# A change to a kernel

A Trainium2 kernel in raw Bass. Each change is traced through the code before it is run; then its result is given, and at the end why.

## The inputs

From the reference program:

~~~python
D_MODEL = 1024
BATCH = 1
SEQ = 256
DEPTH = 2
MEM_LEN = 256
EPS = 1e-6
GLA_HEADS = 4
GLA_DV = 96
GLA_DK = 48
GLA_QK = GLA_HEADS * GLA_DK
GLA_WIDTH = GLA_HEADS * GLA_DV
GLA_GATE_RANK = 16
GLA_TAU = 16.0
GLA_CHUNK = 64
CONV_WIDTH = 256
CONV_K = 3
MLA_HEADS = 6
MLA_NOPE = 64
MLA_ROPE = 32
MLA_V = 64
MLA_Q_RANK = 256
MLA_KV_RANK = 256
MLA_WIDTH = MLA_HEADS * MLA_V
ROPE_BASE = 10000.0
Q_BLOCK = 128
D_MIX = GLA_WIDTH + CONV_WIDTH + MLA_WIDTH
MEM_HEADS = 4
MEM_HEAD_DIM = 128
MEM_INNER = MEM_HEADS * MEM_HEAD_DIM
IN_SPLITS = (GLA_QK, GLA_QK, GLA_WIDTH, GLA_GATE_RANK, GLA_WIDTH,
             CONV_WIDTH, CONV_WIDTH, CONV_WIDTH, CONV_WIDTH,
             MLA_Q_RANK, MLA_KV_RANK, MLA_ROPE, MLA_WIDTH)
IN_WIDTH = sum(IN_SPLITS)
N_A_LAYERS = DEPTH // 2
N_B_LAYERS = DEPTH - N_A_LAYERS
D_FF = 2816
RMS_EPS = 1e-6
S5_GROUP_CH = 16
S5_GROUPS = D_MODEL // S5_GROUP_CH
S5_STATE = 64
DT_MIN = 0.001
DT_MAX = 0.1
N_HEADS = 16
HEAD_DIM = D_MODEL // N_HEADS
def setup_inputs(seed=0):
    out = dict(first_inputs(seed))
    for name, value in second_inputs(seed + 1).items():
        if name != "x":
            out[name + "_2"] = value
    return out
def setup_inputs(seed=0):
    import zlib
    import numpy as np
    out = dict(_drawn_inputs(seed))
    spreads = {}
    factors = {'gla_b_gate': 8.0,
     'gla_norm': 4.701,
     'mla_q_norm': 8.0,
     'mla_kv_norm': 8.0,
     'norm_xattn': 8.0,
     'norm_mem': 8.0,
     'ffn1_norm_2': 4.89,
     'mix_norm_2': 6.037,
     'ffn2_norm_2': 5.372,
     's5_a_re_2': 64.0,
     's5_a_im_2': 2.713,
     's5_log_dt_2': 2.806,
     's5_b_re_2': 3.773,
     's5_b_im_2': 3.841,
     's5_c_re_2': 3.835,
     's5_c_im_2': 3.807,
     'kv_norm_2': 8.0,
     'k_norm_cmp_2': 31.417,
     'k_norm_slc_2': 8.0,
     'k_norm_win_2': 8.0,
     'cmp_pos_k_2': 8.0,
     'q_norm_2': 8.0,
     'cmp_pos_v_2': 8.0}
    for name, (base, spread) in spreads.items():
        noise = np.random.default_rng([zlib.crc32(name.encode()), seed]).standard_normal(out[name].shape)
        drawn = base * np.exp(spread * noise) if base else spread * noise
        out[name] = __import__('jax').numpy.asarray(drawn.astype(out[name].dtype))
    for name, factor in factors.items():
        out[name] = (out[name] * factor).astype(out[name].dtype)
    return out
~~~

## The kernel

This version passes the check below. Parts that the changes do not touch are left out, as marked.

~~~python
import math
from contextlib import ExitStack
import numpy as np
import concourse.bass as bass
from concourse import mybir
F32 = mybir.dt.float32
F32R = mybir.dt.float32r
I32 = mybir.dt.int32
U8 = mybir.dt.uint8
ALU = mybir.AluOpType
ACT = mybir.ActivationFunctionType
AX = mybir.AxisListType
P = 128
SEQ, D, DEPTH = 256, 1024, 2
T = SEQ // P
KT = D // P
EPS = 1e-6
NEG = -1e30
GLA_H, GLA_DV, GLA_DK, GLA_RANK, GLA_TAU, CHUNK = 4, 96, 48, 16, 16.0, 64
GLA_QK, GLA_W = GLA_H * GLA_DK, GLA_H * GLA_DV
CW = 256
# ... lines 22 to 39 left out
NH, HD, NKV = 16, 64, 4
QPK = NH // NKV
CMP_LEN, CMP_STRIDE, CMP_HID = 32, 16, 128
# ... lines 43 to 48 stand in the diff
MAGIC = 12582912.0
GAINS = (["norm_mem0", "norm_mem1", "norm_mix0", "norm_mix1", "norm_xattn0", "norm_xattn1",
          "ffn1_norm0", "ffn1_norm1", "mix_norm0", "mix_norm1", "ffn2_norm0", "ffn2_norm1",
          "kv_norm", "d_skip"])
# ... lines 53 to 59 left out
def bc(ap, axis, n):
    a = [list(x) for x in ap.ap]
    a.insert(axis, [0, n])
    return bass.AP(tensor=ap.tensor, offset=ap.offset, ap=a)
# ... lines 64 to 66 left out
        self.final = False
# ... lines 68 to 70 left out
    def done(self, sem, *labels, frees=()):
        n = self.count[sem] = self.count.get(sem, 0) + 1
        for x in labels:
            assert x not in self.seen, x
            self.seen[x] = (sem, n)
        for bank in frees:
            self.new_frees.setdefault(bank, []).append((sem, n))
        return self.sems[sem], 1
    def when(self, label):
        if not self.final:
            return self.sems["weights_used"], 1
        sem, n = self.values[label]
        return self.sems[sem], n
# ... lines 84 to 87 left out
        self.final = True
def build(nc, book, d, out, bias_rows):
    ctx = ExitStack()
    done, when = book.done, book.when
    with ctx:
        def sb(name, shape, dt=F32):
# ... lines 94 to 108 left out
        rstd = sb("rstd", [P, 120])
        root_inv = sb("root_inv", [P, 120])
        soft = sb("soft", [P, 2, 2, 3, 2])
        arena = sb("arena", [P, ARENA])
        psum = ctx.enter_context(nc.psum_tensor("psum", [P, 8, 512], F32))
        gcol = {}
# ... lines 115 to 141 left out
        mix = area("mix", T, D)
# ... lines 143 to 156 left out
        bgate = area("bgate", GLA_QK)
        gnorm = area("gnorm", GLA_DV)
        wconv = area("wconv", 3, CW)
        wgate = area("wgate", GLA_QK)
        rope_cs = area("rope_cs", 2, T, 16)
        rope_t = area("rope_t", 4, T, 16)
        pos_i = area("pos_i", T)
        part = top[0]
        gz = area("gz", T, GLA_QK)
# ... lines 166 to 176 left out
        go = area("go", T, GLA_W, at=areas["gz"][0])
        gain_rows = area("gain_rows", P, at=areas["gexp"][0])
        cv = area("cv", 3, T, CW, at=areas["gexp"][0])
# ... lines 180 to 197 left out
        for e in ("pe", "act", "dve", "pool"):
            for s in ("setup", "lift", "norm", "acc", "gla", "conv", "mla", "softmax", "mem", "s5", "nsa", "cmp"):
                sem(f"{s}_{e}")
        loads = {}
# ... lines 202 to 208 stand in the diff
        chunks = {}
        def chunk(name, w, c0, n):
            kt = w.shape[0] // P
            per = min(kt, UNIT // n)
            first = len(units)
# ... lines 214 to 249 left out
        def hi_parts(act, upto):
            for u in range(conv_next["act"], min(upto, N_UNITS)):
                s = u % RING
                act.wait_ge(w_landed[s], 32 * (u // RING + 1))
                if u >= RING:
                    act.wait_ge(used, u - RING + 1)
                nc.scalar.activation(w_hi[:, s, 0:size(u)], w_raw[:, s, 0:size(u)], ACT.Copy).then_inc(hi_ready, 1)
            conv_next["act"] = max(upto, conv_next["act"])
        def lo_parts(dve, upto):
            for u in range(conv_next["dve"], min(upto, N_UNITS)):
                s = u % RING
                dve.wait_ge(hi_ready, u + 1)
                nc.vector.tensor_tensor(w_lo[:, s, 0:size(u)], w_raw[:, s, 0:size(u)],
                                        w_hi[:, s, 0:size(u)].bitcast(F32), ALU.subtract).then_inc(lo_ready, 1)
            conv_next["dve"] = max(upto, conv_next["dve"])
# ... lines 265 to 281 left out
        def pe_chunk(pe, name, x_first=0, lifted=None):
            first, n_units, n = chunks[name]
# ... lines 284 to 300 left out
        def chunk_end(name):
            return chunks[name][0] + chunks[name][1]
# ... lines 303 to 312 left out
        def act_lift(act, tag, n, g, first=0):
            for f in range(n // 2):
                act.wait_ge(*when(f"{tag}.turned{f}"))
                b = bank(f"{tag}.turn{f}")
                for c in range(2):
                    k = 2 * f + c
                    nc.scalar.activation(x_hi[:, first + k, :], b[:, c * SEQ:(c + 1) * SEQ], ACT.Copy,
                                         scale=(g[:, k:k + 1] if g is not None else 1.0)
                                         ).then_inc(*done("lift_act", f"{tag}.hi{k}"))
        def dve_lift(dve, tag, n, g, first=0):
            for f in range(n // 2):
                b = bank(f"{tag}.turn{f}")
                for c in range(2):
                    k = 2 * f + c
                    if c == 0:
                        dve.wait_ge(*when(f"{tag}.hi{k + 1}"))
                    lo = x_lo[:, first + k, :]
                    hi = x_hi[:, first + k, :].bitcast(F32)
                    pb = b[:, c * SEQ:(c + 1) * SEQ]
                    fr = (f"{tag}.turn{f}",) if c else ()
                    if g is not None:
                        ins = nc.vector.scalar_tensor_tensor(lo, pb, g[:, k:k + 1], hi, ALU.mult, ALU.subtract)
                    else:
                        ins = nc.vector.tensor_tensor(lo, pb, hi, ALU.subtract)
                    ins.then_inc(*done("lift_dve", f"{tag}.lo{k}", frees=fr))
# ... lines 338 to 396 left out
        def act_exp(act, tag, j, job):
            for i in range(2):
# ... lines 399 to 402 left out
                src = sm_x[:, j % 2, i, 0:nk] if job["bias"] is not None else bank(f"{tag}.s{j}")[:, i * SEQ:i * SEQ + nk]
# ... lines 404 to 427 left out
        def dve_scale(dve, tag, j, job):
# ... lines 429 to 432 left out
            if job["gate"] is not None:
                r2 = soft[:, j % 2, 1, 1, :]
                nc.vector.tensor_tensor(r2, r, job["gate"], ALU.mult).then_inc(*done("softmax_dve", f"{tag}.g{j}"))
# ... lines 436 to 502 left out
        def both(name):
            a, b = COL[name]
# ... lines 505 to 525 stand in the diff
            for r, name in enumerate(("q_norm", "k_norm_cmp", "k_norm_slc", "k_norm_win")):
# ... lines 527 to 550 stand in the diff
                pool.wait_ge(*when(label))
            step(nc.gpsimd.memset(ident[:], 0.0), "ident0")
# ... lines 553 to 578 left out
            pool_zero(pool, 0)
        def pool_zero(pool, l):
            if l:
                pool.wait_ge(*when(f"mla{l - 1}.sm.pv5"))
# ... lines 583 to 594 stand in the diff
            act.wait_ge(*when("gains"))
        def dve_rope_tables(dve):
# ... lines 597 to 599 left out
            dve.wait_ge(loads["positions"], 16)
# ... lines 601 to 616 left out
        def act_rope_tables(act):
# ... lines 618 to 624 stand in the diff
            pe_heads(pe, f"memk{l}", lambda t, i: mk_nat[:, t, i * P:(i + 1) * P], MEM_H, P, [f"memk{l}.nat1"])
        def pe_heads(pe, tag, src, n, width, ready):
# ... lines 627 to 635 left out
        def heads_out(eng, who, tag, dst, n, width, label, scale=None):
            for a in range(n // 2):
                eng.wait_ge(*when(f"{tag}.headed{a}"))
# ... lines 639 to 641 left out
                else:
# ... lines 643 to 653 stand in the diff
            else:
                hi_parts(act, chunks[f"memk{l}"][0] + RING)
            for name, dst, lab in ((f"memk{l}", mk_nat, "nat"), (f"memv{l}", mem_v, "val")):
                hi_parts(act, chunk_end(name) + RING - 1)
                act.wait_ge(used, chunk_end(name))
                for t in range(T):
                    nc.scalar.activation(dst[:, t, :], bank(f"{name}.t{t}"), ACT.Copy, scale=rstd[:, t:t + 1]
                                         ).then_inc(*done("acc_act", f"{name}.{lab}{t}", frees=(f"{name}.t{t}",)))
# ... lines 662 to 672 stand in the diff
        def act_project(act, l, c):
            name = f"in{l}.{c}"
            n0, n = 512 * c, chunks[name][2]
            cuts = sorted({n0, n0 + n} | {x for r in SILU_COLS for x in r if n0 < x < n0 + n})
            hi_parts(act, chunk_end(name) + RING - 1)
            act.wait_ge(used, chunk_end(name))
# ... lines 679 to 687 left out
        def projected(l, c):
            n0 = 512 * c
            n = chunks[f"in{l}.{c}"][2]
            cuts = sorted({n0, n0 + n} | {x for r in SILU_COLS for x in r if n0 < x < n0 + n})
            return f"in{l}.{c}.out{T - 1}.{cuts[-2]}"
        def heads4(ap2, w):
            return ap2.rearrange("p (a k) -> p a k", a=GLA_H) if w else ap2
        def pe_gla_a(pe, l):
            pe.wait_ge(*when(projected(l, 1)))
# ... lines 697 to 704 left out
        def pe_gla_b(pe, l):
            pe.wait_ge(*when(f"gla{l}.glr_t"))
            pe.wait_ge(loads[f"layer{l}"], 64)
# ... lines 708 to 712 left out
        def dve_gla_b(dve, l):
            dve.wait_ge(*when(f"gla{l}.z"))
            dve.wait_ge(loads[f"layer{l}"], 64)
            z = bank(f"gla{l}.zb")[:, 0:T * GLA_QK].rearrange("p (t n) -> p t n", t=T)
            nc.vector.tensor_tensor(gz, z, bc(bgate, 1, T), ALU.add
                                    ).then_inc(*done("gla_dve", f"gla{l}.gz", frees=(f"gla{l}.zb",)))
            dve.wait_ge(*when(f"gla{l}.gz"))
            nc.vector.scalar_tensor_tensor(gm, gz, -1.0, gz, ALU.mult, ALU.min).then_inc(*done("gla_dve", f"gla{l}.abs"))
# ... lines 721 to 725 left out
        def dve_gla_c(dve, l):
            dve.wait_ge(*when(f"gla{l}.ln"))
            dve.wait_ge(*when(f"zero_am{l}"))
            nc.vector.scalar_tensor_tensor(gz, gz, 0.0, gm, ALU.min, ALU.subtract
                                           ).then_inc(*done("gla_dve", f"gla{l}.logs"))
            dve.wait_ge(*when(f"gla{l}.logs"))
            for t in range(T):
                nc.vector.tensor_copy(la[:, t, :, 0:GLA_DK], gz[:, t, :].rearrange("p (a k) -> p a k", a=GLA_H)
                                      ).then_inc(*done("gla_dve", f"gla{l}.la{t}"))
# ... lines 735 to 807 left out
        def pe_gla_e(pe, l):
# ... lines 809 to 815 left out
            pe.wait_ge(*when(f"gla{l}.ke2"))
# ... lines 817 to 823 left out
        def dve_gla_e(dve, l):
            for t in range(T):
                dve.wait_ge(*when(f"gla{l}.a{t}"))
                nc.vector.copy_predicated(am[:, t], bc(cum, 1, GLA_H).bitcast(I32),
                                          bank(f"gla{l}.ab{t}").rearrange("p (a k) -> p a k", a=GLA_H)
                                          ).then_inc(*done("gla_dve", f"gla{l}.am{t}", frees=(f"gla{l}.ab{t}",)))
# ... lines 830 to 833 left out
            for n in range(3):
# ... lines 835 to 837 left out
                for a in range(2):
                    for g in range(2):
# ... lines 840 to 844 left out
                        ins.then_inc(*done("gla_dve", f"gla{l}.s{n}" if last else f"gla{l}.s{n}.{a}{g}",
# ... lines 846 to 861 left out
        def act_gla_f(act, l):
            i = 24 + 8 * l
            for t in range(T):
                act.wait_ge(*when(f"gla{l}.o{t}"))
                nc.scalar.activation(go[:, t, :], bank(f"gla{l}.ob{t}")[:, 0:GLA_W], ACT.Copy
                                     ).then_inc(*done("gla_act", f"gla{l}.go{t}", frees=(f"gla{l}.ob{t}",)))
            act_root(act, f"gla{l}", i, 8)
        def dve_gla_f(dve, l):
            i = 24 + 8 * l
            dve.wait_ge(*when(f"gla{l}.go1"))
            nc.vector.tensor_tensor(gsq, go, go, ALU.mult).then_inc(*done("gla_dve", f"gla{l}.sq"))
            dve.wait_ge(*when(f"gla{l}.sq"))
            nc.vector.tensor_reduce(ssq[:, i:i + 8], gsq.rearrange("p t (a k) -> p (t a) k", a=GLA_H), AX.X, ALU.add
# ... lines 875 to 899 stand in the diff
            for t in range(T):
                o = psum[:, b, t * CW:(t + 1) * CW]
                for k in range(2):
                    s = 1 - k
                    last = nc.tensor.matmul(o, shift[:, s], cv[:, k, t], start=(k == 0), stop=(t == 0 and k == 1))
# ... lines 905 to 907 left out
            last.then_inc(*done("conv_pe", f"conv{l}.moved"))
        def dve_conv_b(dve, l):
            dve.wait_ge(*when(f"conv{l}.moved"))
            dve.wait_ge(*when(f"conv{l}.gate"))
            nc.vector.tensor_tensor(cv[:, 2], cv[:, 2], bank(f"conv{l}.b").rearrange("p (t n) -> p t n", t=T), ALU.add
                                    ).then_inc(*done("conv_dve", f"conv{l}.sum", frees=(f"conv{l}.b",)))
            dve.wait_ge(*when(f"conv{l}.sum"))
            nc.vector.tensor_tensor(mix[:, :, GLA_W:GLA_W + CW], cv[:, 2], both("cb"), ALU.mult
                                    ).then_inc(*done("conv_dve", f"conv{l}.mix"))
        def pe_mla_up(pe, l):
            for nm in ("cq", "ckv"):
                a = COL[nm][0]
                pe_lift(pe, f"mla{l}.{nm}", lambda t, k: proj[:, t, a + k * P:a + (k + 1) * P], 2,
                        lambda f: [projected(l, 4), projected(l, 5)])
            for c in range(2):
                pe_chunk(pe, f"uq{l}.{c}", lifted=None if c else f"mla{l}.cq")
            for c in range(2):
                pe_chunk(pe, f"ukv{l}.{c}", 2, lifted=None if c else f"mla{l}.ckv")
# ... lines 926 to 931 stand in the diff
            act.wait_ge(*when(f"mla{l}.rstd"))
            for c in range(2):
                name = f"uq{l}.{c}"
                hi_parts(act, chunk_end(name) + RING - 1)
                act.wait_ge(used, chunk_end(name))
# ... lines 937 to 940 left out
            for c in range(2):
                name = f"ukv{l}.{c}"
                hi_parts(act, chunk_end(name) + RING - 1)
                act.wait_ge(used, chunk_end(name))
# ... lines 945 to 950 left out
                                         ).then_inc(*done("acc_act", f"{name}.v{t}", frees=(f"{name}.t{t}",)))
# ... lines 952 to 960 stand in the diff
            def rotate(tag, x1, x2, shape, o1, o2, ready):
                for x in ready:
                    dve.wait_ge(*when(x))
                n = shape
# ... lines 965 to 1003 left out
        def dve_mla_out(dve, l):
            a = GLA_W + CW
            for t in range(T):
                dve.wait_ge(*when(f"mla{l}.sm.pv{3 * t + 2}"))
# ... lines 1008 to 1013 stand in the diff
            pe_gla_a(pe, l)
# ... lines 1015 to 1027 left out
            pe_lift(pe, f"mixo{l}", nat(mix), KT,
                    lambda f: [[f"gla{l}.mix"], [f"conv{l}.mix"], [f"mla{l}.mix1"], []][f])
# ... lines 1030 to 1037 stand in the diff
                act_project(act, l, c)
# ... lines 1039 to 1046 left out
            act_mla_up(act, l)
# ... lines 1048 to 1059 stand in the diff
            lo_parts(dve, chunk_end(f"in{l}.4"))
            dve_gla_c(dve, l)
# ... lines 1062 to 1077 stand in the diff
            banks = {}
            pe_lift(pe, f"memq{l}", nat(h), KT, h_ready(f"mixr{l}"))
            pe_chunk(pe, f"wq{l}.0", lifted=f"memq{l}")
            if l == DEPTH - 1:
# ... lines 1082 to 1096 left out
            pe.wait_ge(*when(f"mem{l}.olo1"))
# ... lines 1098 to 1105 stand in the diff
                act_s5_params(act)
            name = f"wq{l}.0"
            hi_parts(act, chunk_end(name) + RING - 1)
            act.wait_ge(used, chunk_end(name))
# ... lines 1110 to 1114 left out
            for t in range(T):
                act.wait_ge(*when(f"mem{l}.sm.pv{2 * t + 1}"))
                nc.scalar.activation(x_hi[:, 0:MEM_H, t * P:(t + 1) * P], bank(f"mem{l}.o{t}").rearrange("p (a k) -> p a k", a=MEM_H), ACT.Copy
# ... lines 1118 to 1125 stand in the diff
            lo_parts(dve, chunk_end(f"wq{l}.0") + RING - 1)
# ... lines 1127 to 1135 left out
        def dve_final(dve):
            dve_norm(dve, "final", 20)
            dve.wait_ge(*when("final.rstd"))
            dve.wait_ge(loads["final"], 16)
            for c in range(2):
                for t in range(T):
                    hv = h[:, t, 512 * c:512 * c + 512]
                    nc.vector.scalar_tensor_tensor(hv, hv, rstd[:, 20 + t:21 + t], nf[:, 512 * c:512 * c + 512], ALU.mult, ALU.mult
                                                   ).then_inc(*done("norm_dve", f"final.h{c}{t}"))
        FF_ACC = (2, 3, 4, 5)
        def ffn_rows(f):
            nm, l = ffn_w[f]
# ... lines 1148 to 1150 left out
        def sp_ffn(sp, f):
            w_in, w_out = ffn_rows(f)
            u0 = ffn_first[f]
            def step_in(u, s0, c):
                for k in range(4):
# ... lines 1156 to 1158 left out
                    for i in range(2):
                        src = w_in[(2 * k + i) * P:(2 * k + i + 1) * P, :].rearrange("p (x n) -> p x n", x=2)
                        sp.dma_start(w_raw[:, s, i * 512:(i + 1) * 512].rearrange("p (x n) -> p x n", x=2),
                                     src[:, :, bass.ds(c * FC, FC)]).then_inc(w_landed[s], 16)
# ... lines 1163 to 1177 left out
        def pe_ffn(pe, f):
# ... lines 1179 to 1186 left out
            def in_unit(u, s, k, first=False):
                pe.wait_ge(lo_ready, u + 1)
                for i in range(2):
                    kt = 2 * k + i
                    if first:
                        pe.wait_ge(*when(f"ffx{f}.lo{kt}"))
# ... lines 1193 to 1236 left out
                out_unit(u0 + 64 + k, (u0 + 64 + k) % RING, k, False, k == 1)
# ... lines 1238 to 1245 stand in the diff
                act.wait_ge(used, c * 6 + (u0 + 2) if not isinstance(c, int) or c else u0 + 4)
                if not isinstance(c, int) or c:
                    act.wait_ge(hid_done, c * 2 + 22 * f)
                elif f:
# ... lines 1250 to 1289 left out
            hi_parts(act, u0 + 66 + RING - 1)
# ... lines 1291 to 1298 stand in the diff
                dve.wait_ge(silu_done, c * 2 + (22 * f + 2))
                if not isinstance(c, int) or c:
                    dve.wait_ge(ftp_done, c + 11 * f)
                elif f:
# ... lines 1303 to 1357 left out
        bb_im = area("bb_im", KT, P)
# ... lines 1359 to 1369 left out
        nc_im = area("nc_im", KT, P)
# ... lines 1371 to 1382 left out
        def pool_s5_loads(pool):
            pool.wait_ge(*when("mla1.mix1"))
            for i, nm in enumerate(("s5_a_re", "s5_a_im")):
                pool.dma_start(s5_par[0:NJ, i, :], d[nm][0].rearrange("(j g) p -> j (g p)", g=2)).then_inc(loads["s5"], 16)
            pool.dma_start(s5_dt[0:NJ, 0:2], d["s5_log_dt"][0].rearrange("(j g) -> j g", g=2)).then_inc(loads["s5"], 16)
            pool.dma_start(rel_nat[0:NBUCKET, :], d["rel_bias"]).then_inc(loads["s5"], 16)
        def pool_s5(pool):
            pool.wait_ge(*when("final.h11"))
            for i, nm in enumerate(("s5_b_re", "s5_b_im")):
                for g in range(2):
                    pool.dma_start(b_nat[64 * g:64 * g + 64, i], d[nm][0].rearrange("(j g) p h -> g p j h", g=2)[g]
                                   ).then_inc(loads["s5b"], 16)
            for i, nm in enumerate(("s5_c_re", "s5_c_im")):
                pool.dma_start(c_nat[:, i], d[nm][0].rearrange("g h p -> (g h) p").rearrange("(t r) p -> r t p", r=P)
                               ).then_inc(loads["s5b"], 16)
# ... lines 1398 to 1412 left out
            pool.wait_ge(loads["s5b"], 96)
# ... lines 1414 to 1438 left out
            pool.dma_start(bias_rows, bc(bias_r[0:NH, 0:SKEW + 1], 1, P)).then_inc(loads["bias_out"], 16)
# ... lines 1440 to 1455 left out
        def act_turns(act, q):
            t = tables(q)
# ... lines 1458 to 1465 stand in the diff
                nc.scalar.activation(t[:, 0, j * SEQ:(j + 1) * SEQ], t_iota, ACT.Copy, scale=s5_sT[:, 1, 4 * q + j:4 * q + j + 1]
# ... lines 1467 to 1479 left out
        def act_s5_params(act):
            act.wait_ge(loads["s5"], 64)
# ... lines 1482 to 1642 left out
        def dve_negated(dve):
            for nm, o in (("c_re", nc_re), ("c_im", nc_im)):
                for f in range(2):
                    dve.wait_ge(*when(f"s5.c_re{f}" if nm == "c_re" else f"s5.{nm}t{f}"))
                    src = bank(f"s5.{nm}b{f}").rearrange("p (a k) -> p a k", a=4)
# ... lines 1648 to 1708 left out
        w2 = area("w2", 2, HD)
# ... lines 1710 to 1718 left out
        gate = area("gate", T, NH, 3)
# ... lines 1720 to 1734 left out
        def pool_kv(pool):
# ... lines 1736 to 1761 left out
            pool.dma_start(BT, shifted).then_inc(loads["bias_in"], 16)
        def sp_kv(sp):
            sp_units(sp, ffn_first[1] + 66, ffn_first[2])
        def pe_kv(pe):
# ... lines 1766 to 1777 left out
            pe.wait_ge(loads["nsa"], 96)
# ... lines 1779 to 1790 left out
            for x in range(2):
                pe.wait_ge(*when(f"cmp.src{x}1"))
# ... lines 1793 to 1817 left out
            b = take(pe, "T", "cmp.kb")
# ... lines 1819 to 1826 stand in the diff
            hi_parts(act, chunk_end("kv.0") + RING - 1)
            act.wait_ge(used, chunk_end("kv.0"))
            for t in range(T):
                nc.scalar.activation(sn[:, t].rearrange("p g (a x) -> p g a x", a=2),
                                     bc(bank(f"kv.0.t{t}").rearrange("p (g x) -> p g x", x=HD), 2, 2), ACT.Copy, scale=r(t)
                                     ).then_inc(*done("acc_act", f"kv.0.src{t}", frees=(f"kv.0.t{t}",)))
            def branch(c):
                hi_parts(act, chunk_end(f"kv.{c}") + RING - 1)
                act.wait_ge(used, chunk_end(f"kv.{c}"))
# ... lines 1836 to 1843 left out
            for s in range(2):
                for f in range(2):
# ... lines 1846 to 1848 left out
                    nc.scalar.activation(src2[HD:P, s, 2 * f:2 * f + 2, 0:SEQ - 1], b[HD:P, :, 1:SEQ], ACT.Copy
                                         ).then_inc(*done("cmp_act", f"cmp.src{s}{f}", frees=(f"cmp.sb{s}{f}",)))
# ... lines 1851 to 1881 left out
            act.wait_ge(*when("cmp.k.rstd"))
# ... lines 1883 to 1887 left out
            for i in range(2):
                r = slice(HD * i, HD * i + HD)
# ... lines 1890 to 1897 stand in the diff
            nc.vector.tensor_tensor(ksq, kn16[:, :, 0:HD], kn16[:, :, 0:HD], ALU.mult).then_inc(*done("nsa_dve", "nsa.ksq"))
# ... lines 1899 to 1902 left out
            dve.wait_ge(*when("nsa.k.rstd"))
# ... lines 1904 to 1909 left out
            for x in range(2):
                src = bank("cmp.ob")[:, P + x * HD:P + (x + 1) * HD]
# ... lines 1912 to 1931 left out
        def pe_nsa(pe):
# ... lines 1933 to 1972 left out
            pe.wait_ge(loads["bias_in"], 16)
            pe_attend(pe, "nsa.sm", jobs, pv)
            pe.wait_ge(*when("nsa.lo11"))
# ... lines 1976 to 1983 stand in the diff
                hi_parts(act, chunk_end(f"qg.{c}") + RING - 1)
                act.wait_ge(used, chunk_end(f"qg.{c}"))
                for t in range(T):
                    r = rstd[:, RI_QN + t:RI_QN + t + 1]
# ... lines 1988 to 1991 left out
                    else:
                        nc.scalar.activation(gate[:, t], b[:, 0:3 * NH].rearrange("p (a x) -> p a x", x=3), ACT.Sigmoid, scale=r
                                             ).then_inc(*done("nsa_act", f"nsa.gate{t}", frees=(f"qg.{c}.t{t}",)))
# ... lines 1995 to 2005 left out
            for t in range(T):
                act.wait_ge(*when(f"nsa.sm.pv{16 * t + 15}"))
                for x in range(2):
                    nc.scalar.activation(x_hi[:, 4 * x:4 * x + 4, t * P:(t + 1) * P],
                                         bank(f"nsa.o{t}{x}").rearrange("p (a k) -> p a k", a=4), ACT.Copy
# ... lines 2011 to 2018 stand in the diff
            for t in range(T):
# ... lines 2020 to 2027 left out
            dve.wait_ge(*when("nsa.q.rstd"))
# ... lines 2029 to 2032 left out
            dve.wait_ge(loads["bias_in"], 16)
            dve.wait_ge(*when("nsa.xc0"))
            dve.wait_ge(*when("nsa.late"))
            for t in range(T):
                n = n_blocks(t)
                x = xc[:, t, :, 0:n]
                first = SEQ - P * (t + 1) + CMP_LEN - 1
# ... lines 2040 to 2046 left out
                nc.vector.tensor_tensor(x, x, bc(cm[:, 2 * t], 2, n), ALU.subtract).then_inc(*done("cmp_dve", f"cmp.sub{t}"))
# ... lines 2048 to 2071 left out
        only = book.upto
        def sp_units(sp, first, last):
            for u in range(first, last):
                src, per, n = units[u]
                s = u % RING
                if u >= RING:
                    sp.wait_ge(hi_ready, u - RING + 1)
                    sp.wait_ge(lo_ready, u - RING + 1)
                for i in range(2):
                    half = slice(i * per // 2, (i + 1) * per // 2)
                    sp.dma_start(w_raw[:, s, 0:per * n].rearrange("p (c n) -> p c n", c=per)[:, half], src[:, half]
                                 ).then_inc(w_landed[s], 16)
# ... lines 2084 to 2091 stand in the diff
            sp.wait_ge(*when("mixo1.turned3"))
            sp.dma_start(nf, rows(d["norm_final"])).then_inc(loads["final"], 16)
            sp_units(sp, chunks["out1.0"][0] + RING, ffn_first[0])
# ... lines 2095 to 2106 left out
            sp.wait_ge(*when({0: "final.h11", 1: "ff0.h11", 2: "s5.h11", 3: "ff1.h11", 4: "nsar.h11", 5: "ff3.h11"}[only]))
            sp.dma_start(out[0].rearrange("(t p) n -> p t n", p=P), h[:, :, :]).then_inc(loads["out"], 16)
            sp.wait_ge(loads["out"], 16)
# ... lines 2110 to 2116 stand in the diff
                pool_kv(pool)
        @block.tensor
# ... lines 2119 to 2179 left out
    book.areas = areas
    book.end()
def kernel(**inputs):
    import concourse.bacc as _bacc
    from concourse.bass_utils import run_bass_kernel_spmd as _run
    book = Book()
    book.upto = 5
# ... lines 2187 to 2199 left out
~~~

## The check

Each version is built for the chip and then run in the instruction-level simulator with its race detector on. The run must end, and the outputs must be finite and agree with the reference within bounds. A version can fail by a data race, a semaphore race, a deadlock, NaN or inf, wrong values, a read of memory that it has not written, or a refusal by the build. The simulator fills memory that was never written with NaN and refuses most reads of bytes that still belong to an earlier tile.

## Change 1, to the kernel above

~~~diff
--- before.py
+++ after.py
@@ -43,6 +43,7 @@
 NCMP = (SEQ - CMP_LEN) // CMP_STRIDE + 1
 NBUCKET, MAXDIST = 32, 128
 ARENA = 25792
+GAIN_LOADS = 20
 SKEW = P + SEQ
 RING = 6
 UNIT = 1024
@@ -202,7 +203,7 @@
         def load_sem(name):
             loads[name] = sem(f"load_{name}")
             return loads[name]
-        for nm in ("x", "gains", "first", "positions", "final", "layer0", "layer1", "out", "s5", "s5b", "nsa", "bias_out", "bias_in"):
+        for nm in ("x", "h", "gains", "positions", "final", "layer0", "layer1", "out", "s5", "s5b", "nsa", "bias_out", "bias_in"):
             load_sem(nm)
         book.start(sems)
         units = []
@@ -505,21 +506,22 @@
             return proj[:, :, a:b]
         def sp_setup(sp):
             sp.dma_start(mix[:, :, :], d["mem"][0].rearrange("(t p) n -> p t n", p=P)).then_inc(loads["x"], 16)
-            sp.dma_start(h[:, :, :], d["x"][0].rearrange("(t p) n -> p t n", p=P)).then_inc(loads["x"], 16)
+        def act_loads(act):
             n = [0]
             def gain_row(r, src, c=0):
-                k = src.shape[0] // P if len(src.shape) == 1 and src.shape[0] > 64 else 1
-                sp.dma_start(gain_rows[r:r + k, c:c + src.shape[0] // k], src.rearrange("(k p) -> k p", k=k)
-                             ).then_inc(loads["gains"], 16)
+                if src.shape[-1] >= P:
+                    src = src.rearrange("l (k p) -> (l k) p" if len(src.shape) == 2 else "(k p) -> k p", p=P)
+                else:
+                    src = src.rearrange("(k p) -> k p", k=1)
+                act.dma_start(gain_rows[r:r + src.shape[0], c:c + src.shape[1]], src).then_inc(loads["gains"], 16)
                 n[0] += 16
             for i, name in enumerate(GAINS):
                 if name == "kv_norm":
-                    src = d["kv_norm"]
+                    gain_row(i * KT, d["kv_norm"])
                 elif name == "d_skip":
-                    src = d["s5_d"][0].rearrange("g c -> (g c)")
-                else:
-                    src = d[name[:-1]][int(name[-1])]
-                gain_row(i * KT, src)
+                    gain_row(i * KT, d["s5_d"][0].rearrange("g c -> (g c)"))
+                elif name[-1] == "0":
+                    gain_row(i * KT, d[name[:-1]])
             for l in range(DEPTH):
                 gain_row(112 + 4 * l, d["mla_q_norm"][l])
                 gain_row(114 + 4 * l, d["mla_kv_norm"][l])
@@ -527,24 +529,24 @@
                 src = d[name][0] if name == "q_norm" else d[name]
                 gain_row(120 + r, src)
                 gain_row(120 + r, src, HD)
-            book.n_gains = n[0]
-            sp.dma_start(pos_i[:, :].bitcast(I32), d["positions"][0].rearrange("(t p) -> p t", p=P),
-                         allow_slow_non_contiguous=True
-                         ).then_inc(loads["positions"], 16)
-            sp_layer_rows(sp, 0)
+            assert n[0] == GAIN_LOADS * 16
+            act.dma_start(pos_i[:, :].bitcast(I32), d["positions"][0].rearrange("(t p) -> p t", p=P),
+                          allow_slow_non_contiguous=True
+                          ).then_inc(loads["positions"], 16)
+            layer_rows(act, 0)
         def rows(src):
             return bass.AP(tensor=src.tensor, offset=src.offset, ap=[[0, P]] + [list(x) for x in src.ap])
-        def sp_layer_rows(sp, l):
+        def layer_rows(eng, l):
             if l:
-                sp.wait_ge(*when("gla0.o_gain1"))
-                sp.wait_ge(*when("conv0.w2"))
-                sp.wait_ge(*when("gla0.z"))
-                sp.wait_ge(*when("gla0.gz"))
+                eng.wait_ge(*when("gla0.o_gain1"))
+                eng.wait_ge(*when("conv0.w2"))
+                eng.wait_ge(*when("gla0.z"))
+                eng.wait_ge(*when("gla0.gz"))
             s = loads[f"layer{l}"]
-            sp.dma_start(bgate[:, :], rows(d["gla_b_gate"][l])).then_inc(s, 16)
-            sp.dma_start(gnorm[:, :], rows(d["gla_norm"][l])).then_inc(s, 16)
-            sp.dma_start(wconv[:, :, :], rows(d["conv_w"][l])).then_inc(s, 16)
-            sp.dma_start(wgate[0:GLA_RANK, :], d["gla_w_gate"][l]).then_inc(s, 16)
+            eng.dma_start(bgate[:, :], rows(d["gla_b_gate"][l])).then_inc(s, 16)
+            eng.dma_start(gnorm[:, :], rows(d["gla_norm"][l])).then_inc(s, 16)
+            eng.dma_start(wconv[:, :, :], rows(d["conv_w"][l])).then_inc(s, 16)
+            eng.dma_start(wgate[0:GLA_RANK, :], d["gla_w_gate"][l]).then_inc(s, 16)
         def pool_setup(pool):
             def step(ins, label):
                 ins.then_inc(*done("setup_pool", label))
@@ -583,12 +585,13 @@
             for b, x in ((la, "la"), (qd, "qd"), (ki, "ki"), (ke, "ke"), (qdz[0], "q0"), (qdz[1], "q1"), (am, "am")):
                 nc.gpsimd.memset(b, 0.0).then_inc(*done("setup_pool", f"zero_{x}{l}"))
         def pe_setup(pe):
-            pe.wait_ge(loads["gains"], book.n_gains)
+            pe.wait_ge(loads["gains"], GAIN_LOADS * 16)
             pe.wait_ge(*when("ident"))
             b = take(pe, "T", "gain_bank")
             nc.tensor.transpose(psum[:, b, 0:124], gain_rows[0:124, :], ident[0:124, 0:124]
                                 ).then_inc(*done("setup_pe", "gains_turned"))
         def act_setup(act):
+            act_loads(act)
             act.wait_ge(*when("gains_turned"))
             nc.scalar.activation(gain[:, 0:124], bank("gain_bank")[:, 0:124], ACT.Copy
                                  ).then_inc(*done("setup_act", "gains", frees=("gain_bank",)))
@@ -618,7 +621,7 @@
             act.wait_ge(*when("rope_c"))
             nc.scalar.activation(rope_cs, rope_cs, ACT.Sin).then_inc(*done("setup_act", "rope"))
         def pe_mem_kv(pe, l):
-            pe.wait_ge(loads["x"], 48 if l else 32)
+            pe.wait_ge(loads["x"], 16 * (l + 1))
             pe_lift(pe, f"memx{l}", nat(mix), KT, lambda f: ["gains"])
             pe_chunk(pe, f"memk{l}", lifted=f"memx{l}")
             pe_chunk(pe, f"memv{l}")
@@ -643,11 +646,10 @@
                     ins = nc.vector.tensor_copy(o, i)
                 ins.then_inc(*done(f"lift_{who}", f"{label}{a}", frees=(f"{tag}.hb{a}",)))
         def act_mem_kv(act, l):
-            if l == 0:
-                act.wait_ge(loads["x"], 32)
-                hi_parts(act, RING)
             act_lift(act, f"memx{l}", KT, gcol[f"norm_mem{l}"])
             if l == 0:
+                hi_parts(act, RING)
+                act.wait_ge(loads["x"], 16)
                 act_squares(act, "mem", lambda t: mix[:, t, :], 0, D, [], [])
                 act_root(act, "mem", 0, 2)
                 act.wait_ge(*when("mem.rstd"))
@@ -662,11 +664,10 @@
             heads_out(act, "act", f"memk{l}", mem_kT, MEM_H, P, f"memk{l}.kT")
         def dve_mem_kv(dve, l):
             if l == 0:
-                dve.wait_ge(loads["x"], 32)
-                lo_parts(dve, RING)
                 dve.wait_ge(*when("gains"))
             dve_lift(dve, f"memx{l}", KT, gcol[f"norm_mem{l}"])
             if l == 0:
+                lo_parts(dve, RING)
                 dve_mean(dve, "mem", 0, 2, D, "mem.sq1")
                 dve_rstd(dve, "mem", 0, 2)
             lo_parts(dve, chunk_end(f"memv{l}") + RING - 1)
@@ -875,25 +876,27 @@
                                     ).then_inc(*done("gla_dve", f"gla{l}.ssq"))
             dve_mean(dve, f"gla{l}", i, 8, GLA_DV, f"gla{l}.ssq")
             dve_rstd(dve, f"gla{l}", i, 8)
-            dve.wait_ge(*when(f"gla{l}.rstd"))
+        def pool_gla_out(pool, l):
+            i = 24 + 8 * l
+            pool.wait_ge(*when(f"gla{l}.rstd"))
             g8 = go.rearrange("p t (a k) -> p (t a) k", a=GLA_H)
-            nc.vector.tensor_tensor(g8, g8, bc(rstd[:, i:i + 8], 2, GLA_DV), ALU.mult
-                                    ).then_inc(*done("gla_dve", f"gla{l}.o_norm"))
-            dve.wait_ge(*when(f"gla{l}.o_norm"))
-            nc.vector.tensor_tensor(g8, g8, bc(gnorm, 1, 8), ALU.mult).then_inc(*done("gla_dve", f"gla{l}.o_gain1"))
-            dve.wait_ge(*when(f"gla{l}.o_gain1"))
-            nc.vector.tensor_tensor(mix[:, :, 0:GLA_W], go, both("ggate"), ALU.mult
-                                    ).then_inc(*done("gla_dve", f"gla{l}.mix"))
-        def dve_conv_a(dve, l):
+            nc.gpsimd.tensor_tensor(g8, g8, bc(rstd[:, i:i + 8], 2, GLA_DV), ALU.mult
+                                    ).then_inc(*done("gla_pool", f"gla{l}.o_norm"))
+            pool.wait_ge(*when(f"gla{l}.o_norm"))
+            nc.gpsimd.tensor_tensor(g8, g8, bc(gnorm, 1, 8), ALU.mult).then_inc(*done("gla_pool", f"gla{l}.o_gain1"))
+            pool.wait_ge(*when(f"gla{l}.o_gain1"))
+            nc.gpsimd.tensor_tensor(mix[:, :, 0:GLA_W], go, both("ggate"), ALU.mult
+                                    ).then_inc(*done("gla_pool", f"gla{l}.mix"))
+        def pool_conv(pool, l):
             for c in (1, 2, 3, 4):
-                dve.wait_ge(*when(projected(l, c)))
-            dve.wait_ge(loads[f"layer{l}"], 64)
-            nc.vector.tensor_tensor(both("cc"), both("cc"), both("ch"), ALU.mult).then_inc(*done("conv_dve", f"conv{l}.u"))
-            dve.wait_ge(*when(f"conv{l}.u"))
+                pool.wait_ge(*when(projected(l, c)))
+            pool.wait_ge(loads[f"layer{l}"], 64)
+            nc.gpsimd.tensor_tensor(both("cc"), both("cc"), both("ch"), ALU.mult).then_inc(*done("conv_pool", f"conv{l}.u"))
+            pool.wait_ge(*when(f"conv{l}.u"))
             for k in range(3):
-                nc.vector.tensor_tensor(cv[:, k], both("cc"), bc(wconv[:, k], 1, T), ALU.mult
-                                        ).then_inc(*done("conv_dve", f"conv{l}.w{k}"))
-            nc.vector.tensor_tensor(both("cb"), both("cb"), both("cgate"), ALU.mult).then_inc(*done("conv_dve", f"conv{l}.gate"))
+                nc.gpsimd.tensor_tensor(cv[:, k], both("cc"), bc(wconv[:, k], 1, T), ALU.mult
+                                        ).then_inc(*done("conv_pool", f"conv{l}.w{k}"))
+            nc.gpsimd.tensor_tensor(both("cb"), both("cb"), both("cgate"), ALU.mult).then_inc(*done("conv_pool", f"conv{l}.gate"))
         def pe_conv(pe, l):
             pe.wait_ge(*when(f"conv{l}.w1"))
             b = take(pe, "S", f"conv{l}.b")
@@ -926,6 +929,7 @@
         def act_mla_up(act, l):
             for x, nm in enumerate(("cq", "ckv")):
                 act_lift(act, f"mla{l}.{nm}", 2, gcol[("q_norm", "kv_norm")[x] + str(l)], first=2 * x)
+            hi_parts(act, chunk_end(f"uq{l}.1"))
             for x, nm in enumerate(("cq", "ckv")):
                 act_squares(act, f"mla{l}.{nm}", lambda t: cols(nm, t), 40 + 8 * l + 2 * x, MLA_R, [], [f"mla{l}.cq.sq1"] if x else [])
             act_root(act, f"mla{l}", 40 + 8 * l, 4)
@@ -952,9 +956,10 @@
         def dve_mla_up(dve, l):
             for x, nm in enumerate(("cq", "ckv")):
                 dve_lift(dve, f"mla{l}.{nm}", 2, gcol[("q_norm", "kv_norm")[x] + str(l)], first=2 * x)
+            lo_parts(dve, chunk_end(f"uq{l}.1"))
             dve_mean(dve, f"mla{l}", 40 + 8 * l, 4, MLA_R, f"mla{l}.ckv.sq1")
             dve_rstd(dve, f"mla{l}", 40 + 8 * l, 4)
-            lo_parts(dve, chunk_end(f"ukv{l}.1") + RING - 1)
+            lo_parts(dve, chunk_end(f"ukv{l}.1"))
             if l == 0:
                 dve.wait_ge(*when("rope"))
             half = ROPE // 2
@@ -1008,6 +1013,8 @@
                 nc.vector.tensor_tensor(mix[:, t, a:a + MLA_W], bank(f"mla{l}.o{t}")[:, 0:MLA_W], cols("mgate", t), ALU.mult
                                         ).then_inc(*done("mla_dve", f"mla{l}.mix{t}", frees=(f"mla{l}.o{t}",)))
         def pe_mixer(pe, l):
+            if l == 0:
+                pe.wait_ge(loads["h"], 16)
             pe_lift(pe, f"mixx{l}", nat(h), KT, h_ready(f"mem{l - 1}") if l else lambda f: [])
             for c in range(3):
                 pe_chunk(pe, f"in{l}.{c}", lifted=None if c else f"mixx{l}")
@@ -1030,8 +1037,10 @@
             for c in range(2):
                 pe_chunk(pe, f"out{l}.{c}", lifted=None if c else f"mixo{l}")
         def act_mixer(act, l):
+            act_lift(act, f"mixx{l}", KT, gcol[f"norm_mix{l}"])
             hi_parts(act, chunks[f"in{l}.0"][0] + RING)
-            act_lift(act, f"mixx{l}", KT, gcol[f"norm_mix{l}"])
+            if l == 0:
+                act.wait_ge(loads["h"], 16)
             act_norm(act, f"mix{l}", 4 + 4 * l, [f"mem{l - 1}.h11"] if l else [], ["mem.sq1"] if l == 0 else [f"norm_x{l - 1}.sq1"])
             act.wait_ge(*when(f"mix{l}.rstd"))
             for c in range(3):
@@ -1048,12 +1057,12 @@
             act_gla_f(act, l)
             heads_out(act, "act", f"mla{l}.q", mqT, MLA_H, MLA_D, f"mla{l}.qT")
             act_attend(act, f"mla{l}.sm", mla_jobs(l))
+            act_lift(act, f"mixo{l}", KT, None)
             hi_parts(act, chunks[f"out{l}.0"][0] + RING)
-            act_lift(act, f"mixo{l}", KT, None)
             hi_parts(act, chunk_end(f"out{l}.1") + RING - 1)
         def dve_mixer(dve, l):
+            dve_lift(dve, f"mixx{l}", KT, gcol[f"norm_mix{l}"])
             lo_parts(dve, chunks[f"in{l}.0"][0] + RING)
-            dve_lift(dve, f"mixx{l}", KT, gcol[f"norm_mix{l}"])
             dve_norm(dve, f"mix{l}", 4 + 4 * l)
             lo_parts(dve, chunk_end(f"in{l}.3") + RING - 1)
             dve_gla_b(dve, l)
@@ -1062,16 +1071,16 @@
             lo_parts(dve, chunk_end(f"in{l}.4") + RING - 1)
             dve_gla_d(dve, l)
             lo_parts(dve, chunk_end(f"in{l}.6"))
-            dve_conv_a(dve, l)
             dve_gla_e(dve, l)
             dve_mla_up(dve, l)
             dve_conv_b(dve, l)
+            lo_parts(dve, chunk_end(f"ukv{l}.1") + RING - 3)
             dve_gla_f(dve, l)
             heads_out(dve, "dve", f"mla{l}.k", mkT, MLA_H, MLA_D, f"mla{l}.kT")
             dve_attend(dve, f"mla{l}.sm", mla_jobs(l))
             dve_mla_out(dve, l)
+            dve_lift(dve, f"mixo{l}", KT, None)
             lo_parts(dve, chunks[f"out{l}.0"][0] + RING)
-            dve_lift(dve, f"mixo{l}", KT, None)
             dve_residual(dve, f"mixr{l}", [f"out{l}.0", f"out{l}.1"])
         def pe_mem(pe, l):
             jobs = mem_jobs(l)
@@ -1098,8 +1107,8 @@
             for c in range(2):
                 pe_chunk(pe, f"wo{l}.{c}")
         def act_mem(act, l):
+            act_lift(act, f"memq{l}", KT, gcol[f"norm_xattn{l}"])
             hi_parts(act, chunks[f"wq{l}.0"][0] + RING)
-            act_lift(act, f"memq{l}", KT, gcol[f"norm_xattn{l}"])
             act_norm(act, f"norm_x{l}", 12 + 4 * l, [f"mixr{l}.h11"], [f"mla{l}.ckv.sq1"])
             act.wait_ge(*when(f"norm_x{l}.rstd"))
             if l == DEPTH - 1:
@@ -1118,8 +1127,8 @@
                                      ).then_inc(*done("mem_act", f"mem{l}.ohi{t}"))
             hi_parts(act, chunk_end(f"wo{l}.1") + RING - 1)
         def dve_mem(dve, l):
+            dve_lift(dve, f"memq{l}", KT, gcol[f"norm_xattn{l}"])
             lo_parts(dve, chunks[f"wq{l}.0"][0] + RING)
-            dve_lift(dve, f"memq{l}", KT, gcol[f"norm_xattn{l}"])
             dve_norm(dve, f"norm_x{l}", 12 + 4 * l)
             if l == DEPTH - 1:
                 dve_s5_params(dve)
@@ -1238,8 +1247,8 @@
         def act_ffn(act, f, early=None, late=None):
             u0 = ffn_first[f]
             i = RI_FFN[f]
+            act_lift(act, f"ffx{f}", KT, gcol[("ffn1_norm", "ffn2_norm")[f % 2] + str(f // 2)])
             hi_parts(act, u0 + RING)
-            act_lift(act, f"ffx{f}", KT, gcol[("ffn1_norm", "ffn2_norm")[f % 2] + str(f // 2)])
             act_norm(act, f"ffn{f}", i, [FFN_AFTER[f] + ".h11"], [FFN_JUNK[f]])
             act.wait_ge(*when(f"ffn{f}.rstd"))
             def silu(c):
@@ -1291,8 +1300,8 @@
         def dve_ffn(dve, f, early=None):
             u0 = ffn_first[f]
             i = RI_FFN[f]
+            dve_lift(dve, f"ffx{f}", KT, gcol[("ffn1_norm", "ffn2_norm")[f % 2] + str(f // 2)])
             lo_parts(dve, u0 + RING)
-            dve_lift(dve, f"ffx{f}", KT, gcol[("ffn1_norm", "ffn2_norm")[f % 2] + str(f // 2)])
             dve_norm(dve, f"ffn{f}", i)
             dve.wait_ge(*when(f"ffn{f}.rstd"))
             def hidden(c):
@@ -1458,8 +1467,8 @@
             if q >= 3:
                 act.wait_ge(*when(f"s5.zp{4 * q - 9}.1"))
             elif q == 2:
-                for x in ("bb_im", "nc_im"):
-                    act.wait_ge(*when(f"s5.{x}1" if x == "bb_im" else "s5.nc_im1"))
+                for x in ("s5.bb_im1", "s5.nc_im1"):
+                    act.wait_ge(*when(x))
             else:
                 act.wait_ge(*when("s5.iota"))
             for j in range(4):
@@ -1819,8 +1828,8 @@
             nc.tensor.transpose(psum[:, b, 0:NKV * NCMP], kc_nat[0:NKV * NCMP].rearrange("p a d -> p (a d)"),
                                 ident[0:NKV * NCMP, 0:NKV * NCMP]).then_inc(*done("cmp_pe", "cmp.kt"))
         def act_kv(act):
+            act_lift(act, "kvx", KT, gcol["kv_norm"])
             hi_parts(act, chunks["kv.0"][0] + RING)
-            act_lift(act, "kvx", KT, gcol["kv_norm"])
             act_norm(act, "kvn", RI_KV, ["ff1.h11"], ["ffn1.sq1"])
             act.wait_ge(*when("kvn.rstd"))
             r = lambda t: rstd[:, RI_KV + t:RI_KV + t + 1]
@@ -1890,8 +1899,8 @@
                 nc.scalar.activation(kcTz[r, i, 0:rows60], bank("cmp.kb")[r, 0:rows60], ACT.Copy, scale=gcol["qk"][r, 1:2]
                                      ).then_inc(*done("cmp_act", f"cmp.kT{i}", frees=(("cmp.kb",) if i else ())))
         def dve_kv(dve):
+            dve_lift(dve, "kvx", KT, gcol["kv_norm"])
             lo_parts(dve, chunks["kv.0"][0] + RING)
-            dve_lift(dve, "kvx", KT, gcol["kv_norm"])
             dve_norm(dve, "kvn", RI_KV)
             lo_parts(dve, chunk_end("kv.2") + RING - 1)
             dve.wait_ge(*when("kv.2.k1"))
@@ -1976,8 +1985,8 @@
             for c in range(2):
                 pe_chunk(pe, f"wo_nsa.{c}")
         def act_nsa(act):
+            act_lift(act, "qx", KT, gcol["mix_norm1"])
             hi_parts(act, chunks["qg.0"][0] + RING)
-            act_lift(act, "qx", KT, gcol["mix_norm1"])
             act_norm(act, "qn", RI_QN, ["ff2.h11"], ["ffn2.sq1"])
             act.wait_ge(*when("qn.rstd"))
             for c in range(3):
@@ -2011,8 +2020,8 @@
                                          ).then_inc(*done("nsa_act", f"nsa.hi{t}{x}"))
             hi_parts(act, chunk_end("wo_nsa.1") + RING - 1)
         def dve_nsa(dve):
+            dve_lift(dve, "qx", KT, gcol["mix_norm1"])
             lo_parts(dve, chunks["qg.0"][0] + RING)
-            dve_lift(dve, "qx", KT, gcol["mix_norm1"])
             dve_norm(dve, "qn", RI_QN)
             lo_parts(dve, chunk_end("qg.2") + RING - 1)
             sq = (sm_p.rearrange("p a b (c x) -> p (a b c) x", x=HD), sm_t.rearrange("p a b (c x) -> p (a b c) x", x=HD))
@@ -2084,8 +2093,10 @@
         @block.sync
         def _(sp):
             sp_setup(sp)
-            sp_units(sp, 0, chunks["out0.0"][0] + RING)
-            sp_layer_rows(sp, 1)
+            sp_units(sp, 0, RING)
+            sp.dma_start(h[:, :, :], d["x"][0].rearrange("(t p) n -> p t n", p=P)).then_inc(loads["h"], 16)
+            sp_units(sp, RING, chunks["out0.0"][0] + RING)
+            layer_rows(sp, 1)
             sp.wait_ge(*when("mixo0.turned3"))
             sp.dma_start(mix[:, :, :], d["mem"][0].rearrange("(t p) n -> p t n", p=P)).then_inc(loads["x"], 16)
             sp_units(sp, chunks["out0.0"][0] + RING, chunks["out1.0"][0] + RING)
@@ -2110,7 +2121,11 @@
         @block.gpsimd
         def _(pool):
             pool_setup(pool)
-            pool_zero(pool, 1)
+            for l in range(DEPTH):
+                if l:
+                    pool_zero(pool, l)
+                pool_conv(pool, l)
+                pool_gla_out(pool, l)
             pool_s5_loads(pool)
             pool_s5(pool)
             if only >= 3:
~~~

### Trace

1. The hunks in order.
 - `GAIN_LOADS = 20` is added.
 - Load semaphore `first` goes and `h` comes.
 - Setup: the `h` load moves to its own semaphore later on SP. Gains, positions and layer-0 rows move to the ACT queue, and the two-layer gains in `GAINS` load in one DMA each.
 - `pe_mem_kv` waits 16·(l+1).
 - In `act_mem_kv`, `dve_mem_kv`, mixer, mem, ffn, kv and nsa, lifts go before `hi_parts`/`lo_parts`.
 - The GLA output tail moves from DVE to Pool as `pool_gla_out` (`go`, `gnorm`, `mix`, `ggate`).
 - `dve_conv_a` becomes `pool_conv` (`cc`, `ch`, `cv`, `wconv`, `cb`).
 - `act_mla_up` and `dve_mla_up` split their part conversions; `dve_mixer` drops `dve_conv_a` and adds `lo_parts(... + RING - 3)`.
 - The S5 wait names are rewritten; the SP and Pool streams are reordered.

2. Does the gain count match? Of 14 `GAINS`, six end in "0" (norm_mem, norm_mix, norm_xattn, ffn1_norm, mix_norm, ffn2_norm), plus `kv_norm` and `d_skip`: 8. Two layers give 4 more and four head norms twice give 8. 8+4+8 = 20, so 320 matches the assert and the PE wait. For `norm_mem`, i=0, a [2,1024] source becomes 16 rows 0:16, covering norm_mem1's rows 8:16. `q_norm` has length 64, becomes one row and is written at columns 0 and 64. The rows run to 123, and PE reads `gain_rows[0:124]`. All are written.

3. Is any read of `h` or `mix` early? `x` now counts one mem load (16), and the second load reaches 32 for l=1, as `16 * (l + 1)` asks. `h` is awaited at 16 in `pe_mixer` and in `act_mixer` before `act_norm`. DVE's later residual into `h` depends on PE products that follow that wait. These hold.

4. Can the lift reorder hang? `act_lift` waits for `turned`, which PE gives from its transposes of activations, and `dve_lift` waits for ACT's `hi`. Neither needs a weight unit of the new chunk. The preceding chunk was converted by `hi_parts(chunk_end + RING - 1)`. No cycle appears.

5. Can the mla split hang? The `uq` and `ukv` matrices have K=256, so kt=2; at n=288 and 384 each chunk is one unit, four units in all. ACT's `hi_parts` for the `uq` units waits for `used` of units five back or more, which lie in the input chunks. DVE's `lo_parts(chunk_end(ukv.1))` waits on `hi_ready` that ACT makes in `act_project`, before the `uq` loop, without needing DVE beyond that unit. `lo_parts(... + RING - 3)` comes after `dve_conv_b`, and ACT reaches those units in the `ukv` loop. It closes.

6. Are the Pool operands legal? `go`, `rstd`, `gnorm`, `mix`, `proj` columns, `cv` and `wconv` are `sb` or `area` tensors in SBUF; none is PSUM, which the Trainium skill's PSUM page bars to GpSimd. Successive dependent Pool instructions carry waits (`o_norm`, `o_gain1`, `conv.u`).

7. Does `pool_gla_out` keep its order? It waits on `gla{l}.rstd`, which follows DVE's square and sum of `go`, themselves behind ACT's `go1`. The `gnorm` reload waits on `gla0.o_gain1`, still a label, now from Pool. For `mix`, the chain through the GLA output matmuls lies after PE's memory lift. The tail is ordered.

8. What waits went with `dve_conv_a`? In the old `dve_mixer` the order was `dve_gla_c`, `lo_parts`, `dve_gla_d`, `lo_parts(in.6)`, `dve_conv_a`. The block's place after `dve_gla_d`, behind its waits, was an ordering of its own. `pool_conv` keeps only `projected(l, c)` for c in 1..4 and `loads[layer]` at 64. Does it need the rest? The destination is `cv[:, k]`, and `cv = area("cv", 3, T, CW, at=areas["gexp"][0])`. That is 3·2·256 = 1536 columns beginning at `gexp`, a GLA work area.

9. When is `gexp` live? The lines of `dve_gla_d` are left out, as is the size of `gexp`. Its name and its place after `gz` make it the exponentials of the cumulated log gates. These can only be made after `gla{l}.logs` and the `la` copies in `dve_gla_c`, and their products feed `dve_gla_d` (`qd`, `ki`, `ke`), which `pe_gla_e` then waits for (`gla{l}.ke2`). So the region is written and read between `dve_gla_c` and the end of `dve_gla_d`.

10. Does `projected(l, 4)` imply that `dve_gla_d` has ended? Chunk `in{l}.4` needs nothing of DVE later than `lo_parts(chunk_end(in.4))`, which stands before `dve_gla_c`. After that, PE can run the chunk and ACT can evacuate it, while DVE still has `dve_gla_c`, further `lo_parts` and `dve_gla_d` to do. No printed wait in `act_project` names a GLA label, and a left-out PSUM bank wait is not shown to order it.

11. First trip, l=0: Pool passes the four projected waits, multiplies `cc` by `ch`, waits `conv0.u`, and writes `cv[:, 0]`, columns 0..511 of the `gexp` region. If ACT still has to write the exponentials there, or DVE still has to read them, nothing printed orders the accesses. The waits inside `pool_conv` (`conv.u`) order Pool with itself only. `pool_zero(0)` came earlier and carries no such edge. For l=1 the preceding `pool_gla_out(0)` and `pool_zero(1)` concern layer 0, so the same gap recurs.

12. Does the other side hold back? `dve_gla_d` precedes `dve_gla_e`, and `dve_conv_b`, the first DVE wait for conv labels, stands after `dve_mla_up`. Neither direction is ordered. Between layers, `dve_conv_b`'s reads of `cv` in layer 0 precede `gla0.rstd` on DVE, which Pool awaits, so that reuse alone is ordered.

13. The S5 wait rewrite yields the same labels, `s5.bb_im1` and `s5.nc_im1`. No fault there.

14. Weighing: counts, loads and handshakes close. The open fault is Pool's write of `cv` over `gexp` without an order to the GLA exponentials' writer and reader. A race detector is expected to report it in layer 0; corrupted gates would be the later symptom. The remaining doubt is the left-out bank waits and the GLA lines.

Verdict before the run: it fails with a data race (chance of passing: 14 in 100).

### Result

The version failed with a data race.

~~~text
RaceCondition: Single-core race (core 0)
WRITE(arena) without proper synchronization with prior op WRITE(arena) which is Activation instruction #110, but this WRITE is only synchronized with Activation instructions through #109.
Prior Instruction I-7056 : ACT Activation wait:S[gla_pe]>=3 out=[dt.float32@arena_set+20740:[[25792, 128], [1, 512]]] in=[dt.float32@psum_set+2560:[[4096, 128], [1, 512]], 0, 0.0625, 0] func=ActivationFunctionType.Exp  update:S[gla_act]++1
Current Instruction I-1251 :  PL TensorTensor wait:S[conv_pool]>=1 out=[dt.float32@arena_set+20740:[[25792, 128], [1, 512]]] in=[dt.float32@arena_set+8336:[[25792, 128], [3120, 2], [1, 256]], dt.float32@arena_set+18050:[[25792, 128], [0, 2], [1, 256]]] op=AluOpType.mult  update:S[conv_pool]++1
~~~

## Trying a fix

Step 11 found this: I-1251 is Pool's `cv[:, 0]` product, waiting `conv_pool` 1; I-7056 is ACT's Exp, #110, at the same offset 20740, while Pool is synchronized only through #109. A repair must order Pool after DVE's reads too; likely `gla{l}.ke2` ends them.

~~~diff
--- before.py
+++ after.py
@@ -894,4 +894,5 @@
             nc.gpsimd.tensor_tensor(both("cc"), both("cc"), both("ch"), ALU.mult).then_inc(*done("conv_pool", f"conv{l}.u"))
             pool.wait_ge(*when(f"conv{l}.u"))
+            pool.wait_ge(*when(f"gla{l}.ke2"))
             for k in range(3):
                 nc.gpsimd.tensor_tensor(cv[:, k], both("cc"), bc(wconv[:, k], 1, T), ALU.mult
~~~

The wait on `gla{l}.ke2` should carry the ACT exponentials and DVE's products from them, in both layers, and nothing before it on DVE needs a conv label, so no cycle is seen. Two risks remain: a left-out reader of `gexp` after `ke2`, and a second fault behind this one, such as a left-out area shared with `go`, which Pool now reads while DVE runs on. Chance of passing: 77 in 100.

The patched version passed the check.

The pass confirms the order for both layers in the simulator; the patched version was not run on a chip. The patch cures the fault, though that `ke2` follows the last reader of `gexp` is a guess at left-out lines. The `cb` product, which does not touch `cv`, now waits too and loses that overlap. "nothing before it on DVE needs a conv label" is false for layer 1: `dve_conv_b` of layer 0 comes first, harmlessly.

## Why change 1 failed

The deciding rule is in the Trainium skill's overview page: engines run in parallel and are ordered only by semaphores. Before the change, the place of `dve_conv_a` after `dve_gla_d` in DVE's stream, behind that block's waits on ACT's exponentials, together with its own wait on `conv.u`, kept the `cv` writes behind the GLA work on `gexp`.

A chip could be harmed too: if Pool goes first, the exponentials overwrite `cv`; if later, `cv` can overwrite live exponentials.

The trace in hindsight. The verdict was right, by the true cause. Steps 8 to 11 decided it: the lost place after `dve_gla_d`, the overlay on `gexp`, and waits that stop at the projections. Step 5 is false in "units five back or more": `act.wait_ge(used, u - RING + 1)` with RING 6 needs u−5 units used, the last being u−6, six back. Its "ACT reaches those units in the `ukv` loop" is false too: with `uq` and `ukv` as four one-unit chunks in a row, `hi_parts` to `chunk_end(uq.1) + RING - 1` in the `uq` loop already reaches `chunk_end(ukv.1) + RING - 3`. No deadlock follows from either. Step 9 guessed the time of the exponentials from the name; the result confirms that an ACT `Exp` writes there. Steps 5, 7 and 10 also lean on left-out lines. The patched version settles, for the simulator, the doubts on loads, lift order and the Pool tail.

To carry over. When a block moves to another engine, list the buffers that it reads and writes, look for other areas whose bytes overlap theirs (here through `at=`), and check that its explicit waits replace the order that its old place in the stream, behind earlier waits, gave.
